# Two transformer blocks with mixed attention and a sixteen-expert feed-forward

A Trainium2 kernel in raw Bass, and a series of changes to it. Each change is traced through the code, then its result is given.

The kernel runs two transformer blocks on 256 tokens in raw engine programs: SP streams weight chunks through a ring of six SBUF slots, PE does the matmuls into eight PSUM banks, and ACT and DVE evict, normalise and apply gates. The expert stage is a loop of `rounds` times eight pairs of experts. Per pair, PE gathers tokens with the `onehot` matrix into `x_bank`, runs the gate, up and down matmuls in `gu_bank`, transposes `act` and `combine`, and scatters the previous pair's `y_pair` through `combT` into four accumulating `out_bank` banks. DVE builds `onehot`, `combine` and `act`, and ACT and DVE each evict half of `xg` and `y_pair`. Counting semaphores, in the pair loop compared with values built from `it = r * PAIRS + pair`, give the order between the engines, and also between dependent instructions of DVE.

## The inputs

The reference program's inputs, by name, type and shape:

~~~text
x: float32 [1, 256, 1024]
norm_g: float32 [1, 1024]
w_in: float32 [1, 1024, 7424]
pool_w: float32 [1, 4, 128, 128]
pool_scale: float32 [1, 512]
sink_logits: float32 [1, 8]
w_proj_a: float32 [1, 512, 1024]
w_proj_b: float32 [1, 512, 1024]
w_proj_c: float32 [1, 512, 1024]
w_out: float32 [1, 1024, 1024]
final_norm_g: float32 [1024]
c_2: float32 [1, 1024]
ada_w_2: float32 [1, 1024, 6144]
ada_b_2: float32 [1, 6144]
norm1_g_2: float32 [1, 1024]
w_in_2: float32 [1, 1024, 5128]
b_forget_2: float32 [1, 8]
w_branch_fox_2: float32 [1, 512, 1024]
w_branch_sb_2: float32 [1, 512, 1024]
w_out_2: float32 [1, 1024, 1024]
norm2_g_2: float32 [1, 1024]
router_group_w_2: float32 [1, 1024, 4]
router_group_b_2: float32 [1, 4]
router_expert_w_2: float32 [1, 1024, 16]
router_expert_b_2: float32 [1, 16]
expert_w_gate_2: float32 [1, 16, 1024, 512]
expert_w_up_2: float32 [1, 16, 1024, 512]
expert_w_down_2: float32 [1, 16, 512, 1024]
final_g_2: float32 [1024]
~~~

## The kernel

This version passes the check below. Parts that the changes do not touch are left out, as marked.

~~~python
from contextlib import ExitStack
import numpy as np
import concourse.bass as bass
from concourse import mybir
F32 = mybir.dt.float32
I32 = mybir.dt.int32
ALU = mybir.AluOpType
ACT = mybir.ActivationFunctionType
X = mybir.AxisListType.X
P = 128
T = 256
TT = T // P
D = 1024
KD = D // P
HD = 64
W512 = 512
EPS = 1e-6
NEG = -1e30
N_MOD = 6
N_EXPERTS = 16
EXPERTS_PER_GROUP = 4
N_GROUPS = 4
FF = 512
SLOTS = 64
PAIRS = N_EXPERTS // 2
WINDOWS = (2, 4, 8, 16)
CHUNK = KD * W512
RING = 6
IN1 = dict(ax=0, az=512, bq=1024, bkv=1536, bz=1792, cq=2304, ck=2816, cv=3328, cz=3840, gate=4352)
IN2 = dict(qa=0, ka=512, va=1024, fa=1536, qb=1544, kb=2056, vb=2568, gate=3080)
VEC = {}
# ... lines 32 to 36 left out
N_VEC = _at
CON = {}
# ... lines 39 to 44 left out
N_CON = _at
# ... lines 46 to 64 left out
    def heads(todo, n=1):
        for _ in range(n):
            h = todo.pop(0)
            for kind, g in (("S", h), ("T", h - 1), ("V", h - 2)):
                if first <= g < last:
                    steps.append((kind, g))
    ada = list(range(2 * N_MOD))
    ada_due = []
    def some_ada():
        if ada_due:
            unit("mod", ada_due.pop(0))
        if ada:
            steps.append(("ada", ada[0]))
            ada_due.append(ada.pop(0))
# ... lines 79 to 158 left out
def chunk_of(step):
    if step[0] == "ada":
        return [("ada", step[1])]
    if step[0] == "unit" and step[1] in ("fm", "tm"):
        return [(step[2],)]
    if step[0] == "unit" and step[1] == "bkv":
        return [("bkv",)]
    if step[0] == "unit" and step[1] == "proj":
        return [("proj", step[2])]
    if step[0] == "unit" and step[1] == "wout":
        return [("wout", step[2], step[4])]
    return []
STEPS, CHUNKS = plan()
UNITS = [s[1:] for s in STEPS if s[0] == "unit"]
ACT_EVICTS = ("cq", "ck", "bq", "ax", "qa", "ka", "qb", "kb")
def evictor(u):
    if u[0] in ("tm", "bkv", "fa", "FT") or (u[0] == "fm" and u[1] in ACT_EVICTS):
        return "act"
    return "dve"
def evict_count(u):
    n = UNITS.index(u)
    return sum(evictor(v) == evictor(u) for v in UNITS[:n + 1])
def last_reader(chunk):
    if chunk[0] == "ada":
        order = [s[1] for s in STEPS if s[0] == "ada"]
        return "dve", order.index(chunk[1]) + 1
    n = [i for i, u in enumerate(UNITS) if chunk in chunk_of(("unit",) + u)][-1]
    return "pe", n + 1
GATED = [u for u in UNITS if u[0] == "fm" and evictor(u) == "dve"]
NORMS = [s[1:] for s in STEPS if s[0] == "norm"] + [(4, 0), (4, 1)]
XN_NORMS = [s for s in NORMS if s[0] in (0, 2, 3)]
def two_block_kernel(nc, a, out):
    x_in, w_in1, w_in2 = a["x"][0], a["w_in"][0], a["w_in_2"][0]
    def k_rows(w, cols):
        return w[:, cols].rearrange("(k p) n -> p k n", p=P)
    def chunk_source(c):
        if c[0] == "ada":
            return k_rows(a["ada_w_2"][0], slice(c[1] * W512, (c[1] + 1) * W512))
        if c[0] == "proj":
            w = dict(a="w_proj_a", b="w_proj_b", c="w_proj_c", f="w_branch_fox_2", s="w_branch_sb_2")[c[1]]
            return k_rows(a[w][0], slice(0, D))
        if c[0] == "wout":
            return k_rows(a[("w_out", "w_out_2")[c[1] - 1]][0], slice(c[2] * W512, (c[2] + 1) * W512))
        if c[0] == "bkv":
            return k_rows(w_in1, slice(IN1["bkv"], IN1["bkv"] + 256))
# ... lines 204 to 207 left out
        elif c[0][0] == "g":
            at, w = IN1["gate"] + W512 * int(c[0][1]), w_in1
        else:
            at, w = IN2["gate"] + W512 * int(c[0][1]), w_in2
        return k_rows(w, slice(at, at + W512))
    with ExitStack() as ctx:
        def sb(name, shape, dt=F32):
            return ctx.enter_context(nc.sbuf_tensor(name, shape, dt))
        def sem(name):
            return ctx.enter_context(nc.semaphore(name))
# ... lines 218 to 226 left out
        gates = sb("gates", [P, 24, T])
        neg_exp = sb("neg_exp", [P, 2, W512])
        ada_acc = sb("ada_acc", [P, W512])
        score = sb("score", [P, 2, 384])
        probT = sb("probT", [P, 2, 384])
# ... lines 232 to 252 left out
        soft = mixed[:, 2, 0:3, :].rearrange("p k t -> p (k t)").rearrange("p (b n) -> p b n", b=2)
        xg = work[:, 0:1024].rearrange("p (k s) -> p k s", k=KD)
        onehot = work[:, 1024:1280].rearrange("p (t e s) -> p t e s", t=TT, e=2)
        combine = work[:, 1280:1536].rearrange("p (t e s) -> p t e s", t=TT, e=2)
        act = work[:, 1536:2048]
        sil = work[:, 2048:3072].rearrange("p (e f) -> p e f", e=2)
        actT = work[:, 3072:3584].rearrange("p (k s) -> p k s", k=4)
        y_pair = work[:, 3584:4608]
        combT = work[:, 4608:4864]
        rt = work[:, 4864:5964]
        bank = [ctx.enter_context(nc.psum_tensor(f"bank{i}", [P, W512], F32)) for i in range(8)]
        unit_bank, score_bank, trans_bank, o_bank = bank[0:3], bank[3:5], bank[5:7], bank[7]
        out_bank = [bank[0], bank[1], bank[2], bank[7]]
        gu_bank, x_bank = bank[3:5], bank[5:7]
        cs = lambda name: con[:, CON[name]]
        ident, ones = cs("ident"), cs("ones")
        x_loaded = [sem(f"x_loaded{t}") for t in range(TT)]
        con_loaded = sem("con_loaded")
        vec_loaded = sem("vec_loaded")
        small_loaded = sem("small_loaded")
        fin1_loaded = sem("fin1_loaded")
        fin2_loaded = sem("fin2_loaded")
        chunk_loaded = [sem(f"chunk_loaded{s}") for s in range(RING)]
        unit_done = sem("unit_done")
        act_evicted = sem("act_evicted")
        dve_evicted = sem("dve_evicted")
        neg_exp_ready = sem("neg_exp_ready")
        ada_done = sem("ada_done")
        c_exp = sem("c_exp")
        sumsq_ready = sem("sumsq_ready")
        ms_ready = sem("ms_ready")
        guess_ready = sem("guess_ready")
        x1_ready = sem("x1_ready")
        xn_ready = sem("xn_ready")
        pooled_ready = sem("pooled_ready")
        scores_done = sem("scores_done")
        scores_masked = sem("scores_masked")
        max_ready = sem("max_ready")
        exp_done = sem("exp_done")
        probs_ready = sem("probs_ready")
        pt_done = sem("pt_done")
        stick_ready = sem("stick_ready")
        pt_evicted = sem("pt_evicted")
        o_done = sem("o_done")
        o_evicted = sem("o_evicted")
        fox_abs = sem("fox_abs")
        fox_log = sem("fox_log")
        fox_ready = sem("fox_ready")
        mods_ready = sem("mods_ready")
        group_shifted = sem("group_shifted")
        group_exp = sem("group_exp")
        sel_ready = sem("sel_ready")
        rounds_ready = sem("rounds_ready")
        dve_chain = sem("dve_chain")
        act_chain = sem("act_chain")
        zero_ready = sem("zero_ready")
        onehot_ready = sem("onehot_ready")
        gather_done = sem("gather_done")
        xg_act = sem("xg_act")
        xg_dve = sem("xg_dve")
        gu_done = sem("gu_done")
        silu_done = sem("silu_done")
        act_ready = sem("act_ready")
        combine_ready = sem("combine_ready")
        actT_done = sem("actT_done")
        combT_done = sem("combT_done")
        actT_evicted = sem("actT_evicted")
        combT_evicted = sem("combT_evicted")
        down_done = sem("down_done")
        y_act = sem("y_act")
        y_dve = sem("y_dve")
        scatter_done = sem("scatter_done")
        x3_ready = sem("x3_ready")
        out_ready = sem("out_ready")
        stored = sem("stored")
        block = ctx.enter_context(nc.Block())
        def evicted(u):
            return (act_evicted if evictor(u) == "act" else dve_evicted), evict_count(u)
        def wait_chunk(eng, c):
            n = CHUNKS.index(c)
            eng.wait_ge(chunk_loaded[n % RING], 16 * (n // RING + 1))
            return ring[:, n % RING, :]
        def dense_uses(s):
            return len(range(s, len(CHUNKS), RING))
        first_expert_slot = len(CHUNKS) % RING
        slot_of = lambda j: (first_expert_slot + j) % RING
        PAIR_LOADS = (("expert_w_gate_2", 0), ("expert_w_up_2", 0), ("expert_w_gate_2", 1),
                      ("expert_w_up_2", 1), ("expert_w_down_2", 0), ("expert_w_down_2", 1))
        def pair_chunk(j):
            c = ring[:, slot_of(j), :]
            return c.rearrange("p (k n) -> p k n", n=W512 if j < 4 else D)
        def pair_loaded(eng, j, it):
            eng.wait_ge(chunk_loaded[slot_of(j)], it * 16 + 16 * (dense_uses(slot_of(j)) + 1))
        @block.sync
        def _(sp):
            def wait_slot_free(n):
                if n >= RING:
                    who, count = last_reader(CHUNKS[n - RING])
                    sp.wait_ge(ada_done if who == "dve" else unit_done, count)
            for n, c in enumerate(CHUNKS):
                wait_slot_free(n)
                src = chunk_source(c)
                dst = ring[:, n % RING, 0:src.shape[1] * src.shape[2]]
                sp.dma_start(dst.rearrange("p (k n) -> p k n", n=src.shape[2]), src)\
                  .then_inc(chunk_loaded[n % RING], 16)
            def load_pair(it, pair, first):
                for j, (name, e) in enumerate(PAIR_LOADS):
                    if first:
                        wait_slot_free(len(CHUNKS) + j)
                    elif j < 4:
                        sp.wait_ge(gu_done, it * 2 - 1 + j // 2)
                    else:
                        sp.wait_ge(down_done, it * 2 - 1 + j - 4)
                    w = a[name][0][bass.ds(pair * 2 + e, 1)]
                    sp.dma_start(pair_chunk(j), w.rearrange("e (k p) n -> p (e k) n", p=P))\
                      .then_inc(chunk_loaded[slot_of(j)], 16)
            load_pair(0, 0, True)
            with sp.Fori(1, PAIRS) as pair:
                load_pair(pair, pair, False)
            sp.wait_ge(rounds_ready, 1)
            rounds = sp.value_load(n_rounds[0:1, 0:1], min_val=1, max_val=T // SLOTS)
            with sp.If(rounds > 1):
                with sp.Fori(1, rounds) as r:
                    with sp.Fori(0, PAIRS) as pair:
                        load_pair(r * PAIRS + pair, pair, False)
            for t in range(TT):
                sp.wait_ge(out_ready, t + 1)
                sp.dma_start(out[0][t * P:(t + 1) * P, :], x_res[:, t, :]).then_inc(stored, 16)
            sp.wait_ge(stored, 16 * TT)
        @block.tensor
        def _(pe):
            def unit(n, u):
# ... lines 385 to 396 left out
                elif kind in ("fm", "tm", "bkv", "fa"):
# ... lines 398 to 413 left out
                    elif kind == "tm":
                        w = wait_chunk(pe, (u[1],)).rearrange("p (k n) -> p k n", n=W512)
                        t = u[2]
                        for k in range(KD):
                            last = nc.tensor.matmul(b[:, :], hT[:, k, t * P:(t + 1) * P], w[:, k, :],
                                                    start=k == 0, stop=k == KD - 1)
                    else:
                        w = wait_chunk(pe, (u[1],)).rearrange("p (k n) -> p k n", n=W512)
                        for j in range(2):
                            n_tile = 2 * u[2] + j
# ... lines 424 to 462 left out
                elif kind == "wout":
                    _, blk, t, half = u
                    w = wait_chunk(pe, ("wout", blk, half)).rearrange("p (k n) -> p k n", n=W512)
                    pe.wait_ge(*evicted(("proj", "a" if blk == 1 else "s", 3)))
                    for k in range(KD):
# ... lines 468 to 503 left out
            def wait_operands(h):
                if h in (0, 8, 16, 24):
                    for u in ((("fm", "cq", 1), ("fm", "ck", 1)), (("fm", "bq", 1), ("bkv",)),
                              (("fm", "qa", 1), ("fm", "ka", 1), ("FT",)), (("fm", "qb", 1), ("fm", "kb", 1)))[h // 8]:
                        pe.wait_ge(*evicted(u))
# ... lines 509 to 527 left out
                b = trans_bank[h % 2]
                if h >= 2:
                    pe.wait_ge(pt_evicted, h - 1)
                pe.wait_ge(probs_ready, h + 1)
                if h < 24:
                    for j in range(3):
                        last = nc.tensor.transpose(b[:, j * P:(j + 1) * P], score[:, h % 2, j * P:(j + 1) * P], ident)
                else:
                    nc.tensor.matmul(b[:, 0:384], cs("suffix"), soft[:, h % 2, :], start=True, stop=False,
                                     skip_group_check=True)
                    last = nc.tensor.matmul(b[:, P:T], ones, soft[:, h % 2, T:T + P], start=False, stop=True,
                                            skip_group_check=True)
                last.then_inc(pt_done, 1)
            def values(h):
                if h in (0, 8, 16, 24):
                    pe.wait_ge(*evicted((("tm", "cv", 1), ("bkv",), ("tm", "va", 1), ("tm", "vb", 1))[h // 8]))
                if h % 2 == 0 and h >= 2:
                    pe.wait_ge(o_evicted, h // 2)
                pe.wait_ge(pt_evicted, h + 1)
                _, _, v = operands(h)
                o = o_bank[HD * (h % 2):HD * (h % 2) + HD, :]
                nc.tensor.matmul(o[:, 0:T], v[0], probT[:, h % 2, 0:T], start=True, stop=False,
                                 skip_group_check=True)
                nc.tensor.matmul(o[:, P:T], v[1], probT[:, h % 2, T:T + P], start=False, stop=True,
                                 skip_group_check=True).then_inc(o_done, 1)
            n = 0
            for s in STEPS:
                if s[0] == "unit":
                    unit(n, s[1:])
                    n += 1
                elif s[0] == "S":
                    scores(s[1])
                elif s[0] == "T":
                    turn(s[1])
                elif s[0] == "V":
                    values(s[1])
            def scatter(start):
                for t in range(TT):
                    for half in range(2):
                        last = nc.tensor.matmul(out_bank[2 * t + half][:, :], combT[:, t * P:(t + 1) * P],
                                                y_pair[:, half * W512:(half + 1) * W512], start=start, stop=True,
                                                skip_group_check=True)
                return last
            def gather(it):
                pe.wait_ge(onehot_ready, it + 1)
                for k in range(KD):
                    for t in range(TT):
                        last = nc.tensor.matmul(x_bank[k // 4][:, (k % 4) * P:(k % 4 + 1) * P],
                                                xn[:, t, k * P:(k + 1) * P],
                                                onehot[:, t].rearrange("p e s -> p (e s)"),
                                                start=t == 0, stop=t == TT - 1)
                last.then_inc(gather_done, 1)
            pe.wait_ge(dve_evicted, evict_count(UNITS[-1]))
            pe.wait_ge(act_evicted, evict_count(("tm", "vb", 1)))
            pe.wait_ge(o_evicted, 16)
            pe.wait_ge(zero_ready, 1)
            scatter(True)
            gather(0)
            rounds = pe.value_load(n_rounds[0:1, 0:1], min_val=1, max_val=T // SLOTS)
            with pe.Fori(0, rounds) as r:
                with pe.Fori(0, PAIRS) as pair:
                    it = r * PAIRS + pair
                    pe.wait_ge(xg_act, it + 1)
                    pe.wait_ge(xg_dve, it + 1)
                    for e in range(2):
                        pe.wait_ge(y_act, it * 2)
                        pe.wait_ge(y_dve, it * 2)
                        pair_loaded(pe, 2 * e, it)
                        pair_loaded(pe, 2 * e + 1, it)
                        for k in range(KD):
                            for half in range(2):
                                last = nc.tensor.matmul(gu_bank[e][HD * half:HD * half + HD, :],
                                                        xg[:, k, e * SLOTS:(e + 1) * SLOTS],
                                                        pair_chunk(2 * e + half)[:, k, :],
                                                        start=k == 0, stop=k == KD - 1, skip_group_check=True)
                        last.then_inc(gu_done, 1)
                    pe.wait_ge(actT_evicted, it)
                    pe.wait_ge(combT_evicted, it)
                    gather(it + 1)
                    pe.wait_ge(y_act, it * 2)
                    pe.wait_ge(y_dve, it * 2)
                    scatter(False).then_inc(scatter_done, 1)
                    pe.wait_ge(xg_act, it + 2)
                    pe.wait_ge(xg_dve, it + 2)
                    pe.wait_ge(act_ready, it * 2 + 2)
                    for k in range(4):
                        last = nc.tensor.transpose(x_bank[0][:, k * P:(k + 1) * P], act[:, k * P:(k + 1) * P], ident)
                    last.then_inc(actT_done, 1)
                    pe.wait_ge(combine_ready, it + 1)
                    for t in range(TT):
                        last = nc.tensor.transpose(x_bank[1][:, t * P:(t + 1) * P],
                                                   combine[:, t].rearrange("p e s -> p (e s)"), ident)
                    last.then_inc(combT_done, 1)
                    pe.wait_ge(actT_evicted, it + 1)
                    for e in range(2):
                        pair_loaded(pe, 4 + e, it)
                        for k in range(4):
                            for half in range(2):
                                last = nc.tensor.matmul(gu_bank[e][HD * half:HD * half + HD, :],
                                                        actT[:, k, e * SLOTS:(e + 1) * SLOTS],
                                                        pair_chunk(4 + e)[:, k, half * W512:(half + 1) * W512],
                                                        start=k == 0, stop=k == 3, skip_group_check=True)
                        last.then_inc(down_done, 1)
            done = rounds * PAIRS
            pe.wait_ge(combT_evicted, done)
            pe.wait_ge(y_act, done * 2)
            pe.wait_ge(y_dve, done * 2)
            scatter(False).then_inc(scatter_done, 1)
        @block.scalar
        def _(act_e):
            links = [0]
            def link(ins):
                links[0] += 1
                ins.then_inc(act_chain, 1)
                act_e.wait_ge(act_chain, links[0])
            for t in range(TT):
                act_e.dma_start(x_res[:, t, :], x_in[t * P:(t + 1) * P, :]).then_inc(x_loaded[t], 16)
            act_e.dma_start(con[:, :], a["con"]).then_inc(con_loaded, 16)
            act_e.dma_start(vec[:, :], a["vec"]).then_inc(vec_loaded, 16)
            act_e.dma_start(fin_g[:, :], a["fin1"]).then_inc(fin1_loaded, 16)
            with nc.allow_non_contiguous_dma(reason="few bytes"):
                act_e.dma_start(pw[:, :, :], a["pool_w"][0].rearrange("g c d -> c g d")).then_inc(small_loaded, 16)
                act_e.dma_start(fa_w[:, :, :], k_rows(w_in2, slice(IN2["fa"], IN2["fa"] + 8))).then_inc(small_loaded, 16)
                act_e.dma_start(rt_w[:, :, :], a["router_w"].rearrange("(k p) n -> p k n", p=P)).then_inc(small_loaded, 16)
            act_e.dma_start(gate_rows[:, :, :], a["gate_b"]).then_inc(vec_loaded, 16)
            act_e.wait_ge(vec_loaded, 32)
            nc.scalar.activation(c_tmp[:, 0, :], vec[:, VEC["c"]], ACT.Exp, scale=-1.0).then_inc(c_exp, 1)
            def norm(n, t):
                i = NORMS.index((n, t))
                if n == 0:
                    act_e.wait_ge(x_loaded[t], 16)
                elif n in (1, 3):
                    act_e.wait_ge(*evicted(("wout", 1 if n == 1 else 2, t, 1)))
                elif n == 2:
                    act_e.wait_ge(x1_ready, t + 1)
                else:
                    act_e.wait_ge(x3_ready, t + 1)
                s = stat[:, i, :]
                nc.scalar.activation(junk, x_res[:, t, :], ACT.Square, accum_out=s[:, 0:1]).then_inc(sumsq_ready, 1)
                act_e.wait_ge(ms_ready, i + 1)
                link(nc.scalar.activation(s[:, 2:3], s[:, 1:2], ACT.Ln))
                nc.scalar.activation(s[:, 3:4], s[:, 2:3], ACT.Exp, scale=-0.5).then_inc(guess_ready, 1)
            def unit(n, u):
                b = unit_bank[n % 3]
                kind = u[0]
                if evictor(u) == "dve":
                    if kind == "fm":
                        i = GATED.index(u)
                        if i >= 2:
                            act_e.wait_ge(*evicted(GATED[i - 2]))
                        act_e.wait_ge(unit_done, n + 1)
                        nc.scalar.activation(neg_exp[:, i % 2, :], b[:, :], ACT.Exp, scale=-1.0)\
                          .then_inc(neg_exp_ready, 1)
                    return
                act_e.wait_ge(unit_done, n + 1)
                if kind == "fm":
                    dst = dict(cq=qm, ck=km, bq=qs, ax=pool_x, qa=qm, ka=km, qb=qs, kb=kb2)[u[1]]
                    scale = HD ** -0.5 if u[1] in ("cq", "bq", "qa", "qb") else 1.0
                    last = nc.scalar.activation(dst[:, 2 * u[2]:2 * u[2] + 2, :].rearrange("p n t -> p (n t)"), b[:, :],
                                                ACT.Copy, scale=scale)
                elif kind == "tm":
                    dst = dict(cv=vm, va=vm, vb=vb2)[u[1]]
# ... lines 690 to 718 left out
            def turned(h):
                act_e.wait_ge(pt_done, h + 1)
                if h >= 2:
                    act_e.wait_ge(o_done, h - 1)
                if h < 24:
                    nc.scalar.activation(probT[:, h % 2, :], trans_bank[h % 2][:, 0:384], ACT.Copy)\
                      .then_inc(pt_evicted, 1)
                else:
                    act_e.wait_ge(stick_ready, h - 23)
                    nc.scalar.activation(probT[:, h % 2, :], score[:, h % 2, :], ACT.Exp).then_inc(pt_evicted, 1)
            def logf():
                act_e.wait_ge(act_evicted, evict_count(("fa",)))
                link(nc.scalar.activation(fox[:, 1, :], fox[:, 0, :], ACT.Abs))
                link(nc.scalar.activation(fox[:, 2, :], fox[:, 1, :], ACT.Exp, scale=-1.0))
                nc.scalar.activation(fox[:, 1, :], fox[:, 2, :], ACT.Ln, bias=1.0).then_inc(fox_log, 1)
# ... lines 734 to 754 left out
            def xg_half(it):
                act_e.wait_ge(gather_done, it + 1)
                for k in range(4):
                    last = nc.scalar.activation(xg[:, k, :], x_bank[0][:, k * P:(k + 1) * P], ACT.Identity,
                                                scale=aff[:, 1, k:k + 1],
                                                bias=mod[:, 6:8, :].rearrange("p c j -> p (c j)")[:, k:k + 1])
                last.then_inc(xg_act, 1)
# ... lines 762 to 764 left out
            with act_e.Fori(0, rounds) as r:
                with act_e.Fori(0, PAIRS) as pair:
                    it = r * PAIRS + pair
                    for e in range(2):
                        act_e.wait_ge(gu_done, it * 2 + e + 1)
# ... lines 770 to 772 left out
                    nc.scalar.activation(actT.rearrange("p k s -> p (k s)"), x_bank[0][:, :], ACT.Copy)\
                      .then_inc(actT_evicted, 1)
                    for e in range(2):
                        act_e.wait_ge(down_done, it * 2 + e + 1)
                        act_e.wait_ge(scatter_done, it + 1)
                        nc.scalar.activation(y_pair[e * SLOTS:(e + 1) * SLOTS, 0:W512], gu_bank[e][0:HD, :], ACT.Copy)\
                          .then_inc(y_act, 1)
            for t in range(TT):
                norm(4, t)
        @block.vector
        def _(dve):
            v = nc.vector
            links = [0]
            def link(ins):
                links[0] += 1
                ins.then_inc(dve_chain, 1)
                dve.wait_ge(dve_chain, links[0])
# ... lines 790 to 816 left out
            def unit(n, u):
# ... lines 818 to 858 left out
                elif kind == "mod":
                    c = u[1]
                    if c // 2 in (2, 5):
                        row = gate_rows[:, c // 2 == 5, (c % 2) * W512:(c % 2 + 1) * W512]
                        last = v.tensor_tensor(row, b[:, :], row, ALU.add)
                    else:
# ... lines 865 to 883 left out
                elif kind == "wout":
                    _, blk, t, half = u
                    x = x_res[:, t, half * W512:(half + 1) * W512]
                    if blk == 1:
                        last = v.tensor_tensor(x, b[:, :], x, ALU.add)
                    else:
                        tmp = neg_exp[:, half, :]
                        link(v.tensor_tensor(tmp, b[:, :], gate_rows[:, 0, half * W512:(half + 1) * W512], ALU.mult))
                        last = v.tensor_tensor(x, x, tmp, ALU.add)
                elif kind == "logit":
# ... lines 894 to 923 left out
            def ada(c):
                w = wait_chunk(dve, ("ada", c)).rearrange("p (k n) -> p k n", n=W512)
                if c:
                    dve.wait_ge(unit_done, UNITS.index(("mod", c - 1)) + 1)
                ins = v.tensor_scalar(ada_acc[:, :], w[:, 0, :], c_act[:, 0:1], None, ALU.mult)
                for k in range(1, KD):
                    link(ins)
                    ins = v.scalar_tensor_tensor(ada_acc[:, :], w[:, k, :], c_act[:, k:k + 1], ada_acc[:, :],
                                                 ALU.mult, ALU.add)
                ins.then_inc(ada_done, 1)
            def mods(i):
                c = (2, 8)[i]
                dve.wait_ge(*evicted(("mod", c + 1)))
                g = vec[:, VEC["norm1_g" if i == 0 else "norm2_g"]]
                v.scalar_tensor_tensor(aff[:, i, :], mod[:, c:c + 2, :].rearrange("p c j -> p (c j)"), 1.0, g,
                                       ALU.add, ALU.mult).then_inc(mods_ready, 1)
# ... lines 940 to 975 left out
            def turned(h):
                if h >= 24:
                    dve.wait_ge(pt_done, h + 1)
                    s = score[:, h % 2, :]
                    v.tensor_tensor(s, s, trans_bank[h % 2][:, 0:384], ALU.subtract).then_inc(stick_ready, 1)
            def outputs(h):
                if h % 2 == 0:
                    return
                dve.wait_ge(o_done, h + 1)
                mixer = (0, 1, 0, 1)[h // 8]
                y = mixed[:, mixer, (h % 8) // 2, :]
                if h < 16:
                    if h in (1, 9):
                        dve.wait_ge(*evicted(("fm", "cz" if h == 1 else "bz", 1)))
                    v.tensor_tensor(y, o_bank[:, 0:T], y, ALU.mult).then_inc(o_evicted, 1)
                else:
                    v.tensor_copy(y, o_bank[:, 0:T]).then_inc(o_evicted, 1)
            def logf():
                dve.wait_ge(fox_log, 1)
                link(v.scalar_tensor_tensor(fox[:, 3, :], fox[:, 0, :], 0.0, fox[:, 1, :], ALU.min, ALU.subtract))
                v.tensor_tensor_scan(fox[:, 4, :], fox_ones[:, :], fox[:, 3, :], 0.0, ALU.mult, ALU.add)\
                 .then_inc(fox_ready, 1)
            def ranks(dst, logits, n, scratch):
                other = logits.unsqueeze(2).to_broadcast([P, n, 4, 4])
                own = logits.unsqueeze(3).to_broadcast([P, n, 4, 4])
                more = rt[:, scratch:scratch + 16 * n].rearrange("p (n i j) -> p n i j", n=n, i=4)
                same = rt[:, scratch + 128:scratch + 128 + 16 * n].rearrange("p (n i j) -> p n i j", n=n, i=4)
                tie = cs("tie").rearrange("p (i j) -> p i j", i=4).unsqueeze(1).to_broadcast([P, n, 4, 4])
                v.tensor_tensor(more, other, own, ALU.is_gt)
                link(v.tensor_tensor(same, other, own, ALU.is_equal))
                link(v.tensor_tensor(same, same, tie, ALU.mult))
                link(v.tensor_tensor(more, more, same, ALU.add))
                link(v.tensor_reduce(dst, more, X, ALU.add))
# ... lines 1009 to 1017 left out
                v.tensor_tensor(ed, el, emax.unsqueeze(2).to_broadcast([P, 8, 4]), ALU.subtract).then_inc(group_shifted, 1)
                grank = rt[:, 150:158].rearrange("p (t g) -> p t g", t=TT)
                erank = rt[:, 160:192].rearrange("p (n e) -> p n e", e=4)
                ranks(grank, gl, TT, 400)
                ranks(erank, el, 8, 700)
                top = rt[:, 200:208]
                two = rt[:, 210:242].rearrange("p (n e) -> p n e", e=4)
                v.tensor_scalar(top, rt[:, 150:158], 0.5, None, ALU.is_lt)
                link(v.tensor_scalar(two, erank, 1.5, None, ALU.is_lt))
                sel = rt[:, 0:32].rearrange("p (n e) -> p n e", e=4)
                v.tensor_tensor(sel, two, top.unsqueeze(2).to_broadcast([P, 8, 4]), ALU.mult).then_inc(sel_ready, 1)
                dve.wait_ge(group_exp, 1)
                gsum, esum, f = rt[:, 250:252], rt[:, 254:262], rt[:, 264:272]
                v.tensor_reduce(gsum, gd, X, ALU.add)
                link(v.tensor_tensor(ed, ed, two, ALU.mult))
                link(v.tensor_reduce(esum, ed, X, ALU.add))
                v.reciprocal(gsum, gsum)
                link(v.reciprocal(f, esum))
                link(v.tensor_tensor(f, f, top, ALU.mult))
                link(v.tensor_tensor(f.rearrange("p (t g) -> p t g", t=TT), f.rearrange("p (t g) -> p t g", t=TT),
                                     gsum.unsqueeze(2).to_broadcast([P, TT, 4]), ALU.mult))
                comb = rt[:, 1000:1036].rearrange("p (t e) -> p t e", t=TT)
                for t in range(TT):
                    last = v.tensor_tensor(comb[:, t, 0:16].rearrange("p (g e) -> p g e", e=4), ed[:, 4 * t:4 * t + 4, :],
                                           f[:, 4 * t:4 * t + 4].unsqueeze(2).to_broadcast([P, 4, 4]), ALU.mult)
                link(last)
                link(v.tensor_copy(comb[:, :, 16:18], comb[:, :, 0:2]))
            def slots():
                dve.wait_ge(*evicted(("rank",)))
                r = rt[:, 344:348]
                for i in range(3):
                    last = v.tensor_scalar(r[:, i:i + 1], rt[:, 340:341], SLOTS * (i + 1) + 0.5, None, ALU.is_gt)
                link(last)
                link(v.tensor_reduce(r[:, 3:4], r[:, 0:3], X, ALU.add))
                v.tensor_scalar(n_rounds[:, :], r[:, 3:4], 1.0, None, ALU.add).then_inc(rounds_ready, 1)
            n = 0
            for s in STEPS:
                if s[0] == "unit":
                    unit(n, s[1:])
                    n += 1
                else:
                    dict(norm=norm, ada=ada, S=probs, T=turned, V=outputs, pool=pool, mods=mods, logf=logf,
                         route=route, slots=slots)[s[0]](*s[1:])
            pos = rt[:, 300:336].rearrange("p (t e) -> p t e", t=TT)
            comb = rt[:, 1000:1036].rearrange("p (t e) -> p t e", t=TT)
            iota = cs("iota").unsqueeze(1).unsqueeze(1).to_broadcast([P, TT, 2, SLOTS])
            def columns(ap, pair):
                return ap[:, :, bass.ds(pair * 2, 2)].unsqueeze(3).to_broadcast([P, TT, 2, SLOTS])
            def xg_half(it):
                dve.wait_ge(gather_done, it + 1)
                for k in range(4, KD):
                    last = v.tensor_scalar(xg[:, k, :], x_bank[1][:, (k - 4) * P:(k - 3) * P], aff[:, 1, k:k + 1],
                                           mod[:, 7, k - 4:k - 3], ALU.mult, ALU.add)
                last.then_inc(xg_dve, 1)
            dve.wait_ge(o_done, 32)
            v.memset(y_pair, 0.0)
            v.memset(combT, 0.0).then_inc(zero_ready, 1)
            v.tensor_tensor(onehot, iota, columns(pos, 0), ALU.is_equal).then_inc(onehot_ready, 1)
            xg_half(0)
            dve.wait_ge(rounds_ready, 1)
            rounds = dve.value_load(n_rounds[0:1, 0:1], min_val=1, max_val=T // SLOTS)
            with dve.Fori(0, rounds) as r:
                with dve.Fori(0, PAIRS) as pair:
                    it = r * PAIRS + pair
                    dve.wait_ge(combT_done, it)
                    dve.wait_ge(onehot_ready, it + 1)
                    v.tensor_tensor(combine, onehot, columns(comb, pair), ALU.mult).then_inc(combine_ready, 1)
                    dve.wait_ge(gather_done, it + 1)
                    dve.wait_ge(combine_ready, it + 1)
                    v.tensor_tensor(onehot, iota, columns(pos, pair + 1), ALU.is_equal).then_inc(onehot_ready, 1)
                    for e in range(2):
                        dve.wait_ge(silu_done, it * 2 + e + 1)
                        v.tensor_tensor(act[e * SLOTS:(e + 1) * SLOTS, :], sil[HD:P, e, :], gu_bank[e][HD:P, :], ALU.mult)\
                         .then_inc(act_ready, 1)
                    xg_half(it + 1)
                    dve.wait_ge(combT_done, it + 1)
                    dve.wait_ge(scatter_done, it + 1)
                    v.tensor_copy(combT, x_bank[1][:, 0:T]).then_inc(combT_evicted, 1)
                    for e in range(2):
                        dve.wait_ge(down_done, it * 2 + e + 1)
                        v.tensor_copy(y_pair[e * SLOTS:(e + 1) * SLOTS, W512:D], gu_bank[e][HD:P, :]).then_inc(y_dve, 1)
                dve.wait_ge(onehot_ready, r * PAIRS + PAIRS + 1)
                v.tensor_scalar(pos, pos, -float(SLOTS), None, ALU.add)
            dve.wait_ge(scatter_done, rounds * PAIRS + 1)
            for t in range(TT):
                for half in range(2):
                    x = x_res[:, t, half * W512:(half + 1) * W512]
                    tmp = neg_exp[:, half, :]
                    link(v.tensor_tensor(tmp, out_bank[2 * t + half][:, :], gate_rows[:, 1, half * W512:(half + 1) * W512], ALU.mult))
                    last = v.tensor_tensor(x, x, tmp, ALU.add)
                last.then_inc(x3_ready, 1)
            for t in range(TT):
                norm(4, t)
_MATRICES = ["x", "w_in", "pool_w", "w_proj_a", "w_proj_b", "w_proj_c", "w_out", "ada_w_2", "w_in_2",
             "w_branch_fox_2", "w_branch_sb_2", "w_out_2", "expert_w_gate_2", "expert_w_up_2", "expert_w_down_2"]
def kernel(**inputs):
    import concourse.bacc as bacc
    from concourse.bass_utils import run_bass_kernel_spmd
    inp = {k: np.asarray(v) for k, v in inputs.items()}
    columns = lambda v: v.reshape(-1, P).T
    rows = lambda v: np.broadcast_to(v.reshape(1, -1), (P, v.size))
    forget = np.zeros((P, 1), np.float32)
    forget[0:8, 0] = inp["b_forget_2"][0]
    router_b = np.concatenate([inp["router_group_b_2"][0], inp["router_expert_b_2"][0]])
    vec = np.concatenate([columns(inp["norm_g"]), columns(inp["norm1_g_2"]), columns(inp["norm2_g_2"]),
                          columns(inp["c_2"]), columns(inp["pool_scale"]), columns(inp["ada_b_2"]), forget,
                          rows(inp["sink_logits"]), rows(router_b), rows(router_b)], 1)
    ada_b = inp["ada_b_2"].reshape(N_MOD, D)
    arrays = {n: np.ascontiguousarray(inp[n]) for n in _MATRICES}
    arrays["con"] = constants()
    arrays["vec"] = np.ascontiguousarray(vec)
    arrays["fin1"] = np.ascontiguousarray(rows(inp["final_norm_g"]))
    arrays["fin2"] = np.ascontiguousarray(rows(inp["final_g_2"]))
    arrays["gate_b"] = np.ascontiguousarray(np.stack([rows(ada_b[2]), rows(ada_b[5])], 1))
    arrays["router_w"] = np.ascontiguousarray(np.concatenate([inp["router_group_w_2"][0], inp["router_expert_w_2"][0]], 1))
    nc = bacc.Bacc("TRN2", target_bir_lowering=False, num_devices=1, dynamic_dma_scratch_size=1024)
    aps = {n: nc.dram_tensor("in_" + n, v.shape, mybir.dt.from_np(v.dtype), kind="ExternalInput").ap()
           for n, v in arrays.items()}
    out = nc.dram_tensor("out", (1, T, D), F32, kind="ExternalOutput").ap()
    two_block_kernel(nc, aps, out)
    result = run_bass_kernel_spmd(nc, [{"in_" + n: v for n, v in arrays.items()}], core_ids=[0])
    return result.results[0]["out"]
~~~

## The check

Each version is built for the chip and then run in the instruction-level simulator with its race detector on. The run must end, and the outputs must be finite and agree with the reference within bounds. A version can fail by a data race (a PSUM bank conflict among them), a semaphore race, a deadlock, NaN or inf, wrong values, a read of memory that it has not written, or a refusal by the build. The simulator fills memory that was never written with NaN and refuses most reads of bytes that still belong to an earlier tile.

## Change 1, to the kernel above

~~~diff
--- before.py
+++ after.py
@@ -1096,7 +1096,6 @@
                     for e in range(2):
                         dve.wait_ge(down_done, it * 2 + e + 1)
                         v.tensor_copy(y_pair[e * SLOTS:(e + 1) * SLOTS, W512:D], gu_bank[e][HD:P, :]).then_inc(y_dve, 1)
-                dve.wait_ge(onehot_ready, r * PAIRS + PAIRS + 1)
                 v.tensor_scalar(pos, pos, -float(SLOTS), None, ALU.add)
             dve.wait_ge(scatter_done, rounds * PAIRS + 1)
             for t in range(TT):
~~~

The change removes the DVE wait on `onehot_ready` that stood between the pair loop and the in-place subtraction on `pos`. Two things are to be checked: whether the round's last `onehot` comparison is known to have finished reading `pos` before the subtraction overwrites it, and whether the subtraction has landed before the next round's first comparison reads `pos`.

In pair 7 of round `r`, `it` is `8r + 7`, and the comparison that reads `columns(pos, pair + 1)` raises `onehot_ready` to `8r + 9` when it completes. In that iteration PE runs `gather(it + 1)`, whose wait on `onehot_ready` asks for `8r + 9`. DVE then enters `xg_half(it + 1)`, which waits for `gather_done` to reach `8r + 9`, the count that this gather gives. The comparison has therefore finished reading `pos` before DVE leaves the pair loop and issues the subtraction.

The subtraction carries no increment. The next round begins with the multiply into `combine`, then `dve.wait_ge(combine_ready, it + 1)`, then the comparison on `columns(pos, pair + 1)`. At `it = 8r + 8` the earlier iterations have given `8r + 8` increments, so the wait needs this multiply's own. The Trainium skill's PSUM page gives VectorE a strict FIFO queue and updates that fire on completion. The multiply stands behind the subtraction, so `pos` has landed when the wait passes.

Verdict: it passes the check.

Result: the version passed the check.

## Change 2, to the kernel above

~~~diff
--- before.py
+++ after.py
@@ -1083,7 +1083,6 @@
                     dve.wait_ge(onehot_ready, it + 1)
                     v.tensor_tensor(combine, onehot, columns(comb, pair), ALU.mult).then_inc(combine_ready, 1)
                     dve.wait_ge(gather_done, it + 1)
-                    dve.wait_ge(combine_ready, it + 1)
                     v.tensor_tensor(onehot, iota, columns(pos, pair + 1), ALU.is_equal).then_inc(onehot_ready, 1)
                     for e in range(2):
                         dve.wait_ge(silu_done, it * 2 + e + 1)
~~~

The change removes the DVE wait on `combine_ready` between the multiply that writes `combine` and the comparison that rewrites `onehot`. Two things are to be checked: whether the multiply has finished reading `onehot` before the comparison overwrites it, and whether the end-of-round subtraction on `pos` has landed before the next round's first comparison reads `pos`.

`v.tensor_tensor(combine, onehot, columns(comb, pair), ALU.mult)` reads all of `onehot`, and the next DVE instruction, the `ALU.is_equal` comparison, writes all of it. In iteration 0 the waits left in front of the comparison ask `combT_done` for 0, `onehot_ready` for 1, met by the comparison ahead of the loop, and `gather_done` for 1, already awaited in `xg_half(0)`. The multiply signals only through `combine_ready`, which nothing here awaits. The write into `onehot` is unordered against the multiply's read, so the check meets a race in the first pair. The Trainium skill's VectorE page describes a drain between operations and reports stale data for a read after a write; for a write after a read between two operations, as here, it reports none, but the check's rule is broken all the same.

The subtraction on `pos` has no increment. The next round's waits on `combT_done`, `onehot_ready` and `gather_done` ask for counts reached by instructions ahead of it, so that read of `pos` is unordered too. It needs a second round, so the `onehot` fault is met first.

Verdict: it fails with a data race.

Result: the version failed with a data race.

~~~text
RaceCondition: Single-core race (core 0)
WRITE(work) without proper synchronization with prior op READ(work) which is DVE instruction #601, but this WRITE is only synchronized with DVE instructions through #596.
Prior Instruction I-3902 : DVE TensorTensor out=[dt.float32@work_set+1280:[[7680, 128], [1, 256]]] in=[dt.float32@work_set+1024:[[7680, 128], [1, 256]], dt.float32@work_set:R[DVE_tmp_3909][[7680, 128], [18, 2], [1, 2], [0, 64]]] op=AluOpType.mult  update:S[combine_ready]++1
Current Instruction I-3912 : DVE TensorTensor out=[dt.float32@work_set+1024:[[7680, 128], [1, 256]]] in=[dt.float32@con_set+1664:[[1808, 128], [0, 2], [0, 2], [1, 64]], dt.float32@work_set:R[DVE_tmp_3921][[7680, 128], [18, 2], [1, 2], [0, 64]]] op=AluOpType.is_equal  update:S[onehot_ready]++1
~~~

## Change 3, to the kernel above

~~~diff
--- before.py
+++ after.py
@@ -305,7 +305,6 @@
         rounds_ready = sem("rounds_ready")
         dve_chain = sem("dve_chain")
         act_chain = sem("act_chain")
-        zero_ready = sem("zero_ready")
         onehot_ready = sem("onehot_ready")
         gather_done = sem("gather_done")
         xg_act = sem("xg_act")
@@ -580,7 +579,9 @@
             pe.wait_ge(dve_evicted, evict_count(UNITS[-1]))
             pe.wait_ge(act_evicted, evict_count(("tm", "vb", 1)))
             pe.wait_ge(o_evicted, 16)
-            pe.wait_ge(zero_ready, 1)
+            pe.wait_ge(y_act, 2)
+            pe.wait_ge(y_dve, 2)
+            pe.wait_ge(combT_evicted, 1)
             scatter(True)
             gather(0)
             rounds = pe.value_load(n_rounds[0:1, 0:1], min_val=1, max_val=T // SLOTS)
@@ -590,8 +591,8 @@
                     pe.wait_ge(xg_act, it + 1)
                     pe.wait_ge(xg_dve, it + 1)
                     for e in range(2):
-                        pe.wait_ge(y_act, it * 2)
-                        pe.wait_ge(y_dve, it * 2)
+                        pe.wait_ge(y_act, it * 2 + 2)
+                        pe.wait_ge(y_dve, it * 2 + 2)
                         pair_loaded(pe, 2 * e, it)
                         pair_loaded(pe, 2 * e + 1, it)
                         for k in range(KD):
@@ -601,11 +602,10 @@
                                                         pair_chunk(2 * e + half)[:, k, :],
                                                         start=k == 0, stop=k == KD - 1, skip_group_check=True)
                         last.then_inc(gu_done, 1)
-                    pe.wait_ge(actT_evicted, it)
-                    pe.wait_ge(combT_evicted, it)
+                    pe.wait_ge(combT_evicted, it + 1)
                     gather(it + 1)
-                    pe.wait_ge(y_act, it * 2)
-                    pe.wait_ge(y_dve, it * 2)
+                    pe.wait_ge(y_act, it * 2 + 2)
+                    pe.wait_ge(y_dve, it * 2 + 2)
                     scatter(False).then_inc(scatter_done, 1)
                     pe.wait_ge(xg_act, it + 2)
                     pe.wait_ge(xg_dve, it + 2)
@@ -1070,8 +1070,9 @@
                                            mod[:, 7, k - 4:k - 3], ALU.mult, ALU.add)
                 last.then_inc(xg_dve, 1)
             dve.wait_ge(o_done, 32)
-            v.memset(y_pair, 0.0)
-            v.memset(combT, 0.0).then_inc(zero_ready, 1)
+            v.memset(y_pair[:, 0:W512], 0.0).then_inc(y_act, 2)
+            v.memset(y_pair[:, W512:D], 0.0).then_inc(y_dve, 2)
+            v.memset(combT, 0.0).then_inc(combT_evicted, 1)
             v.tensor_tensor(onehot, iota, columns(pos, 0), ALU.is_equal).then_inc(onehot_ready, 1)
             xg_half(0)
             dve.wait_ge(rounds_ready, 1)
@@ -1079,7 +1080,6 @@
             with dve.Fori(0, rounds) as r:
                 with dve.Fori(0, PAIRS) as pair:
                     it = r * PAIRS + pair
-                    dve.wait_ge(combT_done, it)
                     dve.wait_ge(onehot_ready, it + 1)
                     v.tensor_tensor(combine, onehot, columns(comb, pair), ALU.mult).then_inc(combine_ready, 1)
                     dve.wait_ge(gather_done, it + 1)
~~~

The change drops `zero_ready`, has the memsets increment `y_act`, `y_dve` and `combT_evicted`, raises several PE waits to match, and removes the waits on `actT_evicted, it` and `combT_done, it`. Two things are to be checked: whether `gather(it + 1)` rewrites `x_bank[0]` only after ACT has copied it to `actT`, and whether the last `scatter(False)` waits for the final iteration's `combT` and `y_pair`.

ACT's copy from `x_bank[0]` into `actT` raises `actT_evicted` once per iteration. In iteration `it - 1` PE passes `pe.wait_ge(actT_evicted, it + 1)` ahead of the down matmuls, which there asks for `it`. `gather(it + 1)` of iteration `it` stands later in PE's program, so `x_bank[0]` has been copied before it is rewritten.

The memsets give `y_act` 2, `y_dve` 2 and `combT_evicted` 1, and each iteration adds 2, 2 and 1. Before any copy of the final iteration the counts stand at `2 + 2 * (done - 1)`, which is `done * 2`, and at `done`. These are the values that the unchanged waits behind the loop ask for. PE's last other wait on ACT is for `actT_evicted`, and ACT writes `y_pair` after that copy. So the first matmul of the last `scatter(False)` reads `y_pair[:, 0:W512]` unordered against ACT's writes there in the final iteration: a data race. The same matmul reads `combT`, whose wait is one copy short too; both faults meet in one instruction, and `y_pair` alone fails it.

Verdict: it fails with a data race.

Result: the version failed with a data race.

~~~text
RaceCondition: Single-core race (core 0)
READ(work) without proper synchronization with prior op WRITE(work) which is Activation instruction #278, but this READ is only synchronized with Activation instructions through #277.
Prior Instruction I-2707 : ACT Activation wait:S[scatter_done]>=R[Activation_tmp_2701] out=[dt.float32@work_set+3584:[[7680, 64], [1, 512]]] in=[dt.float32@bank3_set:[[512, 64], [1, 512]], 0, 1, 0] func=ActivationFunctionType.Copy  update:S[y_act]++1
Current Instruction I-2215 :  PE Matmult wait:S[y_dve]>=R[PE_tmp_2211] out=[dt.float32@bank0_set:[[512, 128], [1, 512]]] in=[dt.float32@work_set+3584:[[7680, 128], [1, 512]], dt.float32@work_set+4608:[[7680, 128], [1, 128]]] start_tensor_calc=False stop_tensor_calc=True tile_size=(128, 128) tile_position=(0, 0) 
Prior Instruction Traceback:
  File 
~~~

## Change 4, on top of change 1

~~~diff
--- before.py
+++ after.py
@@ -590,8 +590,8 @@
                     pe.wait_ge(xg_act, it + 1)
                     pe.wait_ge(xg_dve, it + 1)
                     for e in range(2):
-                        pe.wait_ge(y_act, it * 2)
-                        pe.wait_ge(y_dve, it * 2)
+                        pe.wait_ge(y_act, it * 2 + e)
+                        pe.wait_ge(y_dve, it * 2 + e)
                         pair_loaded(pe, 2 * e, it)
                         pair_loaded(pe, 2 * e + 1, it)
                         for k in range(KD):
@@ -1083,7 +1083,6 @@
                     dve.wait_ge(onehot_ready, it + 1)
                     v.tensor_tensor(combine, onehot, columns(comb, pair), ALU.mult).then_inc(combine_ready, 1)
                     dve.wait_ge(gather_done, it + 1)
-                    dve.wait_ge(combine_ready, it + 1)
                     v.tensor_tensor(onehot, iota, columns(pos, pair + 1), ALU.is_equal).then_inc(onehot_ready, 1)
                     for e in range(2):
                         dve.wait_ge(silu_done, it * 2 + e + 1)
~~~

The change makes the PE waits on `y_act` and `y_dve` before the gate and up matmuls depend on `e`, and removes the DVE wait on `combine_ready`. Two things are to be checked: whether `y_act` and `y_dve` can reach the awaited counts before that iteration's down matmuls are issued, and whether the subtraction on `pos` lands before the next round's `onehot` comparison reads it.

In iteration 0 with `e = 1`, PE asks `y_act` and `y_dve` for 1. Both rise only in the copies into `y_pair`, on ACT and DVE, and the first such copy on each engine waits for `down_done` to reach 1. `down_done` rises in the down matmuls, which stand later in the same PE iteration. PE waits for ACT and DVE while they wait for PE, with all three counts at 0: a deadlock.

The subtraction on `pos` has no increment, and no wait left before the next round's comparison counts it. That fault lies behind round 0, which DVE cannot leave.

DVE reaches another fault without PE's `e = 1` matmuls. In iteration 0 the multiply reads `onehot`, and the comparison then writes it behind `gather_done >= 1`, which `gather(0)` gave ahead of the loop. The multiply's `combine_ready` increment is not awaited, so write and read are unordered. The deadlock shows only when no engine can go on, so this race is met first. The drain that the VectorE page describes between operations does not change this: the check asks for a wait or an explicit drain between the two.

Verdict: it fails with a data race.

Result: the version failed with a data race.

~~~text
RaceCondition: Single-core race (core 0)
WRITE(work) without proper synchronization with prior op READ(work) which is DVE instruction #601, but this WRITE is only synchronized with DVE instructions through #596.
Prior Instruction I-3904 : DVE TensorTensor out=[dt.float32@work_set+1280:[[7680, 128], [1, 256]]] in=[dt.float32@work_set+1024:[[7680, 128], [1, 256]], dt.float32@work_set:R[DVE_tmp_3911][[7680, 128], [18, 2], [1, 2], [0, 64]]] op=AluOpType.mult  update:S[combine_ready]++1
Current Instruction I-3914 : DVE TensorTensor out=[dt.float32@work_set+1024:[[7680, 128], [1, 256]]] in=[dt.float32@con_set+1664:[[1808, 128], [0, 2], [0, 2], [1, 64]], dt.float32@work_set:R[DVE_tmp_3923][[7680, 128], [18, 2], [1, 2], [0, 64]]] op=AluOpType.is_equal  update:S[onehot_ready]++1
~~~

## Change 5, to the kernel above

~~~diff
--- before.py
+++ after.py
@@ -580,7 +580,9 @@
             pe.wait_ge(dve_evicted, evict_count(UNITS[-1]))
             pe.wait_ge(act_evicted, evict_count(("tm", "vb", 1)))
             pe.wait_ge(o_evicted, 16)
-            pe.wait_ge(zero_ready, 1)
+            pe.wait_ge(y_act, 2)
+            pe.wait_ge(y_dve, 2)
+            pe.wait_ge(combT_evicted, 1)
             scatter(True)
             gather(0)
             rounds = pe.value_load(n_rounds[0:1, 0:1], min_val=1, max_val=T // SLOTS)
@@ -590,8 +592,8 @@
                     pe.wait_ge(xg_act, it + 1)
                     pe.wait_ge(xg_dve, it + 1)
                     for e in range(2):
-                        pe.wait_ge(y_act, it * 2)
-                        pe.wait_ge(y_dve, it * 2)
+                        pe.wait_ge(y_act, it * 2 + 2)
+                        pe.wait_ge(y_dve, it * 2 + 2)
                         pair_loaded(pe, 2 * e, it)
                         pair_loaded(pe, 2 * e + 1, it)
                         for k in range(KD):
@@ -601,11 +603,10 @@
                                                         pair_chunk(2 * e + half)[:, k, :],
                                                         start=k == 0, stop=k == KD - 1, skip_group_check=True)
                         last.then_inc(gu_done, 1)
-                    pe.wait_ge(actT_evicted, it)
-                    pe.wait_ge(combT_evicted, it)
+                    pe.wait_ge(combT_evicted, it + 1)
                     gather(it + 1)
-                    pe.wait_ge(y_act, it * 2)
-                    pe.wait_ge(y_dve, it * 2)
+                    pe.wait_ge(y_act, it * 2 + 2)
+                    pe.wait_ge(y_dve, it * 2 + 2)
                     scatter(False).then_inc(scatter_done, 1)
                     pe.wait_ge(xg_act, it + 2)
                     pe.wait_ge(xg_dve, it + 2)
@@ -629,9 +630,9 @@
                                                         start=k == 0, stop=k == 3, skip_group_check=True)
                         last.then_inc(down_done, 1)
             done = rounds * PAIRS
-            pe.wait_ge(combT_evicted, done)
-            pe.wait_ge(y_act, done * 2)
-            pe.wait_ge(y_dve, done * 2)
+            pe.wait_ge(combT_evicted, done + 1)
+            pe.wait_ge(y_act, done * 2 + 2)
+            pe.wait_ge(y_dve, done * 2 + 2)
             scatter(False).then_inc(scatter_done, 1)
         @block.scalar
         def _(act_e):
@@ -1070,8 +1071,9 @@
                                            mod[:, 7, k - 4:k - 3], ALU.mult, ALU.add)
                 last.then_inc(xg_dve, 1)
             dve.wait_ge(o_done, 32)
-            v.memset(y_pair, 0.0)
-            v.memset(combT, 0.0).then_inc(zero_ready, 1)
+            v.memset(y_pair[:, 0:W512], 0.0).then_inc(y_act, 2)
+            v.memset(y_pair[:, W512:D], 0.0).then_inc(y_dve, 2)
+            v.memset(combT, 0.0).then_inc(combT_evicted, 1)
             v.tensor_tensor(onehot, iota, columns(pos, 0), ALU.is_equal).then_inc(onehot_ready, 1)
             xg_half(0)
             dve.wait_ge(rounds_ready, 1)
@@ -1079,7 +1081,6 @@
             with dve.Fori(0, rounds) as r:
                 with dve.Fori(0, PAIRS) as pair:
                     it = r * PAIRS + pair
-                    dve.wait_ge(combT_done, it)
                     dve.wait_ge(onehot_ready, it + 1)
                     v.tensor_tensor(combine, onehot, columns(comb, pair), ALU.mult).then_inc(combine_ready, 1)
                     dve.wait_ge(gather_done, it + 1)
~~~

The change signals the memsets through `y_act`, `y_dve` and `combT_evicted`, raises the PE waits on these, and removes the waits on `zero_ready`, `actT_evicted, it` and `combT_done, it`. Two things are to be checked: whether every wait on the three semaphores allows for the memsets' increments, and whether `combine` and `x_bank[0]` are rewritten only after their previous contents have been read.

The memsets add 2 to `y_act`, 2 to `y_dve` and 1 to `combT_evicted`, and the copies of each iteration add 2, 2 and 1. When iteration `it - 1` is finished the totals are `it * 2 + 2`, `it * 2 + 2` and `it + 1`. PE asks for these before the gate and up matmuls, before `gather(it + 1)` and before `scatter(False)`. Before `scatter(True)` it asks for 2, 2 and 1, and behind the loop for `done * 2 + 2` twice and `done + 1`. Each wait needs every increment up to its point and no more, so none passes early and none is out of reach.

The transposes that read `combine` raise `combT_done`, and in iteration `it - 1` DVE waits for it to reach `it` before its copy into `combT`, hence before the next multiply. `x_bank[0]` is read by ACT twice. PE awaits `xg_act` at `it + 1` on entering the iteration, and has awaited `actT_evicted` at `it` ahead of the previous down matmuls. Both stand before `gather(it + 1)`.

Verdict: it passes the check.

Result: the version passed the check.

## Change 6, on top of change 5

This one passes the check and is taken as given; some later changes start from it.

~~~diff
--- before.py
+++ after.py
@@ -305,7 +305,6 @@
         rounds_ready = sem("rounds_ready")
         dve_chain = sem("dve_chain")
         act_chain = sem("act_chain")
-        zero_ready = sem("zero_ready")
         onehot_ready = sem("onehot_ready")
         gather_done = sem("gather_done")
         xg_act = sem("xg_act")
~~~

## Change 7, on top of change 6

~~~diff
--- before.py
+++ after.py
@@ -602,10 +602,11 @@
                                                         pair_chunk(2 * e + half)[:, k, :],
                                                         start=k == 0, stop=k == KD - 1, skip_group_check=True)
                         last.then_inc(gu_done, 1)
-                    pe.wait_ge(combT_evicted, it + 1)
+                    pe.wait_ge(actT_evicted, it)
+                    pe.wait_ge(combT_evicted, it)
                     gather(it + 1)
-                    pe.wait_ge(y_act, it * 2 + 2)
-                    pe.wait_ge(y_dve, it * 2 + 2)
+                    pe.wait_ge(y_act, it * 2)
+                    pe.wait_ge(y_dve, it * 2)
                     scatter(False).then_inc(scatter_done, 1)
                     pe.wait_ge(xg_act, it + 2)
                     pe.wait_ge(xg_dve, it + 2)
@@ -629,9 +630,9 @@
                                                         start=k == 0, stop=k == 3, skip_group_check=True)
                         last.then_inc(down_done, 1)
             done = rounds * PAIRS
-            pe.wait_ge(combT_evicted, done + 1)
-            pe.wait_ge(y_act, done * 2 + 2)
-            pe.wait_ge(y_dve, done * 2 + 2)
+            pe.wait_ge(combT_evicted, done)
+            pe.wait_ge(y_act, done * 2)
+            pe.wait_ge(y_dve, done * 2)
             scatter(False).then_inc(scatter_done, 1)
         @block.scalar
         def _(act_e):
~~~

The change lowers the PE waits on `combT_evicted`, `y_act` and `y_dve` before both `scatter(False)` calls by the memsets' increments, and restores the wait on `actT_evicted, it`. Two things are to be checked: whether the in-loop `scatter(False)` reads `combT` only after the previous iteration's copy has landed, and whether the last one reads `y_pair` only after the final iteration's copies have landed.

With the memset's 1 counted, `pe.wait_ge(combT_evicted, it)` needs only `it - 1` copies. Earlier in the same iteration, however, PE has passed `pe.wait_ge(y_dve, it * 2 + 2)` ahead of the gate and up matmuls: 2 from the memset and 2 from each of the `it` earlier iterations. DVE issues the copy into `combT` in front of its two copies into `y_pair`, and VectorE's queue is strict FIFO with a drain between operations. The in-loop `scatter(False)` therefore reads a `combT` that has landed.

Behind the loop no gate and up matmuls stand before the scatter. `y_act` holds `2 + 2 * (done - 1)` before the final copies, which is the `done * 2` now asked for, and `combT_evicted` holds `done` likewise. PE's last other wait on ACT, `actT_evicted`, covers ACT no further than the copy in front of the final `y_pair` ones. The first matmul reads `y_pair[:, 0:W512]` unordered against ACT's write: a data race. Its `combT` operand is one copy short too, a second fault in the same instruction.

Verdict: it fails with a data race.

Result: the version failed with a data race.

~~~text
RaceCondition: Single-core race (core 0)
READ(work) without proper synchronization with prior op WRITE(work) which is Activation instruction #278, but this READ is only synchronized with Activation instructions through #277.
Prior Instruction I-2708 : ACT Activation wait:S[scatter_done]>=R[Activation_tmp_2702] out=[dt.float32@work_set+3584:[[7680, 64], [1, 512]]] in=[dt.float32@bank3_set:[[512, 64], [1, 512]], 0, 1, 0] func=ActivationFunctionType.Copy  update:S[y_act]++1
Current Instruction I-2216 :  PE Matmult wait:S[y_dve]>=R[PE_tmp_2212] out=[dt.float32@bank0_set:[[512, 128], [1, 512]]] in=[dt.float32@work_set+3584:[[7680, 128], [1, 512]], dt.float32@work_set+4608:[[7680, 128], [1, 128]]] start_tensor_calc=False stop_tensor_calc=True tile_size=(128, 128) tile_position=(0, 0) 
Prior Instruction Traceback:
  File 
~~~

## Change 8, on top of change 6

~~~diff
--- before.py
+++ after.py
@@ -602,10 +602,11 @@
                                                         pair_chunk(2 * e + half)[:, k, :],
                                                         start=k == 0, stop=k == KD - 1, skip_group_check=True)
                         last.then_inc(gu_done, 1)
-                    pe.wait_ge(combT_evicted, it + 1)
+                    pe.wait_ge(actT_evicted, it)
+                    pe.wait_ge(combT_evicted, it)
                     gather(it + 1)
-                    pe.wait_ge(y_act, it * 2 + 2)
-                    pe.wait_ge(y_dve, it * 2 + 2)
+                    pe.wait_ge(y_act, it * 2)
+                    pe.wait_ge(y_dve, it * 2)
                     scatter(False).then_inc(scatter_done, 1)
                     pe.wait_ge(xg_act, it + 2)
                     pe.wait_ge(xg_dve, it + 2)
~~~

The change lowers the in-loop PE waits on `combT_evicted`, `y_act` and `y_dve` before `gather(it + 1)` and `scatter(False)` by the memsets' increments, and restores the wait on `actT_evicted, it`. Two things are to be checked: whether the previous copy from `x_bank[1]` to `combT` is known complete before these two calls, and whether the waits ahead of the gate and up matmuls cover the scatter's read of `y_pair`.

In iteration `it - 1` DVE copies `x_bank[1]` into `combT` and then makes two copies into `y_pair`, each raising `y_dve`. With the memset's 2, `y_dve` reaches `it * 2 + 2` only at the second of them. PE asks for that value ahead of the gate and up matmuls, which stand before `gather(it + 1)` and `scatter(False)`. VectorE's queue is strict FIFO with a drain between operations, so the `combT` copy is complete by then, although `pe.wait_ge(combT_evicted, it)` alone would need only `it - 1` copies. For `it = 0` the memset of `combT` was awaited before `scatter(True)`.

The same place also asks `y_act` for `it * 2 + 2`: 2 from the memset and both ACT copies of every earlier iteration. Together the two waits cover both halves of `y_pair`, and the scatter follows in PE's program. Iteration `it`'s own copies stand behind waits for `scatter_done` at `it + 1`, so they cannot overwrite it early. Behind the loop PE still asks for `done + 1` and `done * 2 + 2`, the full totals.

Verdict: it passes the check.

Result: the version passed the check.

## Change 9, to the kernel above

~~~diff
--- before.py
+++ after.py
@@ -1079,7 +1079,6 @@
             with dve.Fori(0, rounds) as r:
                 with dve.Fori(0, PAIRS) as pair:
                     it = r * PAIRS + pair
-                    dve.wait_ge(combT_done, it)
                     dve.wait_ge(onehot_ready, it + 1)
                     v.tensor_tensor(combine, onehot, columns(comb, pair), ALU.mult).then_inc(combine_ready, 1)
                     dve.wait_ge(gather_done, it + 1)
~~~

The change removes the DVE wait on `combT_done, it` at the top of the pair loop, ahead of the multiply that writes `combine`. Two things are to be checked: whether another DVE wait ensures that the previous iteration's transposes have read `combine` before it is overwritten, and whether that ordering also holds from the last pair of one round to the first pair of the next.

In every iteration PE transposes both halves of `combine` into `x_bank[1]`, and the last transpose raises `combT_done` to `it + 1`. The Trainium skill's TensorE page states that matmuls complete in program order, and a transpose is a matmul, so this count covers both reads. DVE passes `dve.wait_ge(combT_done, it + 1)` in the same iteration, before its copy into `combT`. The next multiply into `combine` stands later in DVE's program, in the iteration where the removed wait asked for that same count. For `it = 0` the removed wait asked for 0, and no transpose had yet read `combine`.

`it = r * PAIRS + pair` runs on across rounds. Pair 7 of round `r` has `it = 8r + 7` and waits for `combT_done` to reach `8r + 8`; pair 0 of the next round has `it = 8r + 8` and needs exactly that count. Between the two stand the wait on `onehot_ready` and the subtraction on `pos`, which lies in `rt`, outside `combine`. The order holds at the round's edge too.

Verdict: it passes the check.

Result: the version passed the check.
